# A change to a kernel

A Trainium2 kernel in Tile for eight cores. Each change is traced through the code before it is run; then its result is given, and at the end why.

## The inputs

From the reference program:

~~~python
D_MODEL = 1024
BATCH = 1
SEQ = 512
DEPTH = 4
N_MIXERS = 3
ATTN_HEADS = 16
ATTN_KV_HEADS = 2
ATTN_GROUP = ATTN_HEADS // ATTN_KV_HEADS
HEAD_DIM = 64
WINDOW = 128
QKV_DIM = (ATTN_HEADS + 2 * ATTN_KV_HEADS) * HEAD_DIM
CONV_WIDTH = 31
HGRN_EXPAND = 128
HGRN_HEADS = D_MODEL // HGRN_EXPAND
HGRN_KDIM = HGRN_EXPAND
HGRN_VDIM = D_MODEL // HGRN_HEADS
FORGET_DIM = HGRN_HEADS * HGRN_KDIM
HGRN_CHUNK = 64
D_FF = 4 * D_MODEL
NORM_EPS = 1e-6
N_ATTN_LAYERS = (DEPTH + 2) // 3
N_CONV_LAYERS = (DEPTH + 1) // 3
N_HGRN_LAYERS = DEPTH // 3
kernel_name = "hybrid_swa_conformer_hgrn2_trunk"
_drawn_inputs = setup_float32
def setup_float32(seed: int = 0) -> dict:
    key = jax.random.key(0)
    ks = jax.random.split(key, 24)
    nrm = lambda k, shape, s: jax.random.normal(k, shape, jnp.float32) * s
    D = D_MODEL
    return {
        "x": nrm(ks[0], (BATCH, SEQ, D), 1.0),
        "attn_w_qkv": nrm(ks[1], (N_ATTN_LAYERS, D, QKV_DIM), D ** -0.5),
        "attn_sinks": nrm(ks[2], (N_ATTN_LAYERS, ATTN_HEADS), 0.5),
        "attn_w_o": nrm(ks[3], (N_ATTN_LAYERS, ATTN_HEADS * HEAD_DIM, D), (ATTN_HEADS * HEAD_DIM) ** -0.5),
        "conv_w_pw1": nrm(ks[4], (N_CONV_LAYERS, D, 2 * D), D ** -0.5),
        "conv_b_pw1": nrm(ks[5], (N_CONV_LAYERS, 2 * D), 0.02),
        "conv_w_dw": nrm(ks[6], (N_CONV_LAYERS, CONV_WIDTH, D), CONV_WIDTH ** -0.5),
        "conv_b_dw": nrm(ks[7], (N_CONV_LAYERS, D), 0.02),
        "conv_ln_g": 1.0 + nrm(ks[8], (N_CONV_LAYERS, D), 0.02),
        "conv_ln_b": nrm(ks[9], (N_CONV_LAYERS, D), 0.02),
        "conv_w_pw2": nrm(ks[10], (N_CONV_LAYERS, D, D), D ** -0.5),
        "conv_b_pw2": nrm(ks[11], (N_CONV_LAYERS, D), 0.02),
        "hgrn_w_qfig": nrm(ks[12], (N_HGRN_LAYERS, D, 2 * FORGET_DIM + 2 * D), D ** -0.5),
        "hgrn_lower_bounds": nrm(ks[13], (DEPTH, FORGET_DIM), 0.1),
        "hgrn_norm_g": 1.0 + nrm(ks[14], (N_HGRN_LAYERS, D), 0.02),
        "hgrn_w_o": nrm(ks[15], (N_HGRN_LAYERS, D, D), D ** -0.5),
        "norm_mixer": 1.0 + nrm(ks[16], (DEPTH, D), 0.02),
        "norm_mlp": 1.0 + nrm(ks[17], (DEPTH, D), 0.02),
        "mlp_w1": nrm(ks[18], (DEPTH, D, D_FF), D ** -0.5),
        "mlp_w2": nrm(ks[19], (DEPTH, D_FF, D), D_FF ** -0.5),
        "final_norm": 1.0 + nrm(ks[20], (D,), 0.02),
    }
def setup_float32(seed=0):
    import zlib
    import numpy as np
    out = dict(_drawn_inputs(seed))
    spreads = {}
    factors = {'conv_b_pw1': 19.442,
     'conv_b_dw': 15.77,
     'conv_ln_g': 47.592,
     'conv_ln_b': 46.51,
     'conv_b_pw2': 27.377,
     'hgrn_lower_bounds': 8.0,
     'hgrn_norm_g': 31.217,
     'norm_mixer': 3.382,
     'final_norm': 25.106,
     'attn_sinks': 4.074,
     'norm_mlp': 3.638}
    for name, (base, spread) in spreads.items():
        noise = np.random.default_rng([zlib.crc32(name.encode()), seed]).standard_normal(out[name].shape)
        drawn = base * np.exp(spread * noise) if base else spread * noise
        out[name] = __import__('jax').numpy.asarray(drawn.astype(out[name].dtype))
    for name, factor in factors.items():
        out[name] = (out[name] * factor).astype(out[name].dtype)
    return out
def setup_inputs():
    return {k: jnp.asarray(v).astype(jnp.bfloat16) for k, v in setup_float32(0).items()}
~~~

## The kernel

This version passes the check below. Parts that the changes do not touch are left out, as marked.

~~~python
import math
import numpy as np
from concourse import mybir
import concourse.bass as bass
import concourse.tile as tile
AX = ("core_a", "core_b", "hbm")
BF = mybir.dt.bfloat16
F32 = mybir.dt.float32
ACT = mybir.ActivationFunctionType
ALU = mybir.AluOpType
NL = 4
EPS = 1e-6
GROUP = [list(range(8))]
AG = "R p f -> S p R f"
A2A = "R p S f -> S p R f"
NS = 4
T = 128
FFLOOR = math.exp(-9.7)
def input_shard_spec():
    return {
        "mlp_w1": (None, None, AX),
        "mlp_w2": (None, AX, None),
# ... lines 23 to 36 left out
def alibi_table():
    q = np.arange(128)[:, None]
    s = np.arange(256)[None, :]
    dist = 128 + q - s
    ok = (dist >= 0) & (dist < 128)
    t = np.zeros((8, 128, 512), np.float32)
    for h in range(16):
        slope = np.float32(2.0 ** (-8.0 * (h + 1) / 16))
        t[h // 2, :, (h % 2) * 256:(h % 2 + 1) * 256] = np.where(ok, -slope * dist.astype(np.float32), -1e30)
    return t
def bf_consts():
    import ml_dtypes
    c = np.zeros((128, 516), np.float32)
    c[:, 0:128] = np.eye(128)
    s = np.arange(128)[:, None]
    t = np.arange(128)[None, :]
    c[:, 128:256] = (s // 32 == t // 32) & (s <= t)
    c[:, 256:384] = 1.0 / 1024
    c[:, 384:512] = 1.0
    c[:, 512:516] = np.arange(128)[:, None] // 32 == np.arange(4)[None, :]
    return c.astype(ml_dtypes.bfloat16)
BIAS = 4.0
WARM = 11
def span(ap):
    es = mybir.dt.size(ap.dtype)
    ps, pn = ap.ap[0]
    off = ap.offset
    p0, f0 = off // ps, off % ps
    ext = sum((n - 1) * abs(st) for st, n in list(ap.ap)[1:])
    return ap.name, p0, p0 + pn, f0 * es, (f0 + ext + 1) * es
def cols(ap):
    n = 1
    for d in list(ap.shape)[1:]:
        n *= d
    return n
def in_psum(ap):
    return ap.space == bass.MemoryType.PSUM
class Op:
    __slots__ = ("i", "opts", "deps", "users", "s", "prio", "start", "done", "eng", "kind", "dur", "ndep", "ready", "inst", "rel", "after", "first")
class Plan:
    def __init__(self):
        self.ops, self.acc, self.s = [], {}, 0
    def add(self, opts, w, r, kind="op", dur=0.0, rel=0.0):
        o = Op()
        o.i, o.opts, o.s, o.kind, o.dur, o.rel = len(self.ops), opts, self.s, kind, dur, rel
        o.users, o.inst, o.after, o.first = [], None, [], False
        deps = {}
        pe = "pe" in opts
        for aps, wr in ((r, False), (w, True)):
            for ap in aps:
                n, p0, p1, f0, f1 = span(ap)
                bank = in_psum(ap)
                for (q0, q1, g0, g1, i, iw) in self.acc.get(n, ()):
                    hit = p0 < q1 and q0 < p1 and f0 < g1 and g0 < f1 or bank and pe != ("pe" in self.ops[i].opts)
                    if (wr or iw) and hit and i != o.i:
                        if kind == "load" and self.ops[i].kind == "load":
                            deps.update((d, True) for d in self.ops[i].deps)
                        else:
                            deps[i] = True
        for aps, wr in ((r, False), (w, True)):
            for ap in aps:
                n, p0, p1, f0, f1 = span(ap)
                lst = self.acc.setdefault(n, [])
                if wr:
                    lst[:] = [x for x in lst if not (p0 <= x[0] and x[1] <= p1 and f0 <= x[2] and x[3] <= f1)]
                lst.append((p0, p1, f0, f1, o.i, wr))
        o.deps = sorted(deps)
        for d in o.deps:
            self.ops[d].users.append(o.i)
        self.ops.append(o)
        return o
    @staticmethod
    def lat(a, b):
        if a.kind in ("send", "load"):
            return 0.0
        if a.eng == "pe":
            return 0.0 if b == "pe" else 0.2
        return 0.14
    def schedule(self):
        ops = self.ops
        for o in reversed(ops):
            c = min(c for c, _ in o.opts.values())
            tail = max((ops[u].prio for u in o.users), default=0.0)
            o.prio = c + tail + {"send": 0.7 + o.dur, "load": 2.0 + o.dur}.get(o.kind, 0.15)
            if o.first:
                o.prio = 1e4 - o.i
        for o in ops:
            o.ndep, o.ready = len(o.deps), o.rel
        free = {e: 0.0 for e in ("pe", "act", "dve", "pool", "sp")}
        pend = {e: [] for e in free}
        dma = 0.0
        for o in ops:
            if not o.ndep:
                for e in o.opts:
                    pend[e].append(o)
        order = []
        rank = lambda o: o.prio + BIAS * (NS - 1 - o.s)
        while len(order) < len(ops):
            best = None
            for e, lst in pend.items():
                if lst:
                    lst[:] = [o for o in lst if o.start is None] if e in ("act", "dve") else lst
                if not lst:
                    continue
                t = max(free[e], min(o.ready + o.opts[e][0] * 0.0 for o in lst))
                if best is None or t < best[0]:
                    best = (t, e)
            t, e = best
            o = max((o for o in pend[e] if o.ready <= t + 1e-9), key=rank)
            pend[e].remove(o)
            c = o.opts[e][0]
            o.start, o.eng = t, e
            free[e] = t + c
            o.done = t + c
            if o.kind == "send":
                dma = max(dma, t + c + 0.37) + o.dur
                o.done = dma + 0.3
            elif o.kind == "load":
                dma = max(dma, t + 1.4) + o.dur
                o.done = dma + 0.6
            order.append(o)
            for u in o.users:
                v = ops[u]
                v.ndep -= 1
                if not v.ndep:
                    v.ready = v.rel
                    for e2 in v.opts:
                        pend[e2].append(v)
                    for d in v.deps:
                        a = ops[d]
                        v.ready = max(v.ready, a.done + (0.14 if len(v.opts) > 1 and a.eng != "pe" and a.kind == "op" else self.lat(a, e2)))
        self.length = max(o.done for o in ops)
        return sorted(order, key=lambda o: (o.start, o.i))
class K:
    def __init__(self, tc, ins, outs):
        self.tc, self.nc, self.ins, self.out = tc, tc.nc, ins, outs[0]
    def run(self):
        tc = self.tc
        with (
            tc.sbuf_pool(name="per", bufs=1) as per,
            tc.psum_pool(name="ps", bufs=1) as ps,
            tc.manual_schedule(),
        ):
            self.per, self.psp = per, ps
            self.tiles, self.plan = {}, Plan()
            self.body()
    def p(self, shape, dt, name):
        if name not in self.tiles:
            self.tiles[name] = self.per.tile(shape, dt, name=name)
        return self.tiles[name]
    w = p
    def mm(self, lst, r, w):
        nc = self.nc
        cost = 0.0
        for out, l, rh, st, sp in lst:
            cost += cols(rh) * (4 if rh.dtype == F32 else 1) / 1950
        def fn():
            for out, l, rh, st, sp in lst:
                i = nc.tensor.matmul(out, lhsT=l, rhs=rh, start=st, stop=sp)
                if not hasattr(fn,'f'): fn.f = i.ins.name
            return i
        return self.plan.add({"pe": (cost, fn)}, w, r)
    def tr(self, out, in_, ident):
        return self.plan.add({"pe": (0.07, lambda: self.nc.tensor.transpose(out, in_, ident))}, [out], [in_, ident])
    def act(self, out, in_, func, bias=None, scale=None, accum=None):
        kw = {k: v for k, v in (("bias", bias), ("scale", scale), ("accum_out", accum)) if v is not None}
        isap = lambda v: v is not None and not isinstance(v, float)
        cost = cols(out) / 1200 + 0.09 + 0.093 * sum(map(isap, (scale,))) + (0.05 if isap(bias) else 0) + (0.093 if accum is not None else 0)
        r = [in_] + [v for v in (bias, scale) if isap(v)]
        return self.plan.add({"act": (cost, lambda: self.nc.scalar.activation(out, in_, func, **kw))}, [out] + ([accum] if accum is not None else []), r)
    def dve_cost(self, out, ins, kind):
        n = cols(out)
        if any(in_psum(a) for a in ins + [out]):
            rate = 1
        else:
            b16 = all(a.dtype == BF for a in ins + [out])
            rate = {"ts": 4 if b16 else 2, "tt": 2 if b16 else 1, "stt": 1}[kind]
        return n / 960 / rate + 0.07
    def tt(self, out, a, b, op):
        return self.plan.add({"dve": (self.dve_cost(out, [a, b], "tt"), lambda: self.nc.vector.tensor_tensor(out, a, b, op=op))}, [out], [a, b])
    def stt(self, out, a, sc, b, op0, op1):
        r = [a, b] + ([] if isinstance(sc, float) else [sc])
        return self.plan.add({"dve": (self.dve_cost(out, [a, b], "stt") + 0.06, lambda: self.nc.vector.scalar_tensor_tensor(out, a, sc, b, op0=op0, op1=op1))}, [out], r)
    def ts(self, out, a, s1, s2, op0, op1=None):
        aps = [v for v in (s1, s2) if v is not None and not isinstance(v, float)]
        kw = {} if op1 is None else {"op1": op1}
        return self.plan.add({"dve": (self.dve_cost(out, [a], "ts") + 0.06 * len(aps), lambda: self.nc.vector.tensor_scalar(out, a, s1, s2, op0=op0, **kw))}, [out], [a] + aps)
    def dve(self, cost, fn, w, r):
        return self.plan.add({"dve": (cost, fn)}, w, r)
    def copy(self, out, in_, scale=None):
        nc = self.nc
        ap = scale is not None
        c_act = cols(out) / 1200 + 0.09 + (0.093 if ap else 0)
        c_dve = self.dve_cost(out, [in_], "ts") + (0.06 if ap else 0)
        f_act = (lambda: nc.scalar.activation(out, in_, ACT.Copy, scale=scale)) if ap else (lambda: nc.scalar.activation(out, in_, ACT.Copy))
        f_dve = (lambda: nc.vector.tensor_scalar(out, in_, scale, None, op0=ALU.mult)) if ap else (lambda: nc.vector.tensor_copy(out, in_))
        return self.plan.add({"act": (c_act, f_act), "dve": (c_dve, f_dve)}, [out], [in_] + ([scale] if ap else []))
    def memset(self, ap, v):
        return self.plan.add({"dve": (cols(ap) / 960 + 0.02, lambda: self.nc.vector.memset(ap, v))}, [ap], [])
    def load(self, out, in_, dur, eng="sp", rel=0.0):
        q = {"sp": self.nc.sync, "act": self.nc.scalar}[eng]
        return self.plan.add({eng: (max(0.57, dur) if eng == "sp" else 0.6, lambda: q.dma_start(out=out, in_=in_))}, [out], [], "load", dur, rel)
    def send(self, dst, src, pat, rearr=False, hold=None, join=None):
        k = self.used if join is None else self.held
        self.used += join is None
        kw = {"rearrange": pat} if rearr else {"repeat": pat}
        nb = 1
        for d in dst.shape:
            nb *= d
        dur = nb * mybir.dt.size(dst.dtype) / 360e3 + 0.01
        def fn():
            sem = self.slots[k]
            inc = self.cc.remote_dma_broadcast_einops(dst, src, remote_sem=sem, **kw)
            if hold is not None:
                hold.extend([k, inc, dst])
            elif join is not None:
                self.cc.wait_inc(sem, inc + join[1], acquire=[dst, join[2]])
            else:
                self.cc.wait_inc(sem, inc, acquire=[dst])
        if hold is not None:
            self.joined, self.held = dst, k
        return self.plan.add({"pool": (0.1, fn)}, [dst] if join is None else [dst, self.joined], [src], "send", dur)
    def proj(self, out, w, c0, c1, act):
        self.mm([(out, w[:, b, c0:c1], act[:, b, :], b == 0, b == 7) for b in range(8)], [w[:, :, c0:c1], act[:]], [out])
    def proj_tok(self, out, w, c0, c1, act):
        self.mm([(out, act[:, b, :], w[:, b, c0:c1], b == 0, b == 7) for b in range(8)], [w[:, :, c0:c1], act[:]], [out])
    def one(self, out, l, rh):
        self.mm([(out, l, rh, True, True)], [l, rh], [out])
    def setup(self):
        nc, ins = self.nc, self.ins
# ... lines 267 to 269 left out
        self.load(self.xt[0][:], xv[0], 0.73, "act")
        eye = nc.inline_tensor(consts[:, 0:128].copy())
        self.eye = self.p([128, 128], BF, "eye")
        self.load(self.eye[:], eye[:, :], 0.2, "act")
        self.ident = self.eye[:]
        pr0 = self.p([8, 128], BF, "pr0")
        self.load(pr0[:], ins["norm_mixer"][0, :].rearrange("(b f) -> b f", f=128), 0.05, "act")
# ... lines 277 to 285 left out
        pr1 = self.p([9, 128], BF, "pr1")
        self.plan.add({"act": (1.3, lambda: nc.scalar.add_instruction(mybir.InstLoadActFuncSet(name=nc.get_next_instruction_name(), act_func_set_id=6, engine=mybir.EngineType.Activation, ins=[], outs=[])))}, [], [])
        self.wq = {j: (self.p([128, 8, 128], BF, "wq"), self.p([128, 8, 128], BF, "wkv")) for j in range(2)}
        self.wo = {l: self.p([128, 8, 128], BF, f"wo{l % 2}") for l in range(NL)}
        self.w1 = {l: self.p([128, 8, 512], BF, f"w1{l % 2}") for l in range(NL)}
        self.w2 = {l: self.p([128, 4, 1024], BF, f"w2{l % 2}") for l in range(NL)}
        self.diag = self.p([128, 32, 128], BF, "dq")
        self.wqfig = self.diag[:].rearrange("p (b c) f -> p b (c f)", b=8)
        self.wpw1 = self.p([128, 8, 256], BF, "wpw1")
        self.load_mixer(0)
# ... lines 296 to 302 left out
        self.load(self.alibi[:], ab[bass.ds(pid, 1), :, :].rearrange("o p (h s) -> p (o h) s", h=2), 0.73)
        self.load(self.xt[3][:], xv[3], 0.73)
        self.load(self.x_own[:], ins["x"][0].rearrange("(n p) f -> p n f", p=128)[:, :, bass.ds(pid * 128, 128)], 0.7)
        self.load(pr1[0:4, :], ins["norm_mixer"][:, bass.ds(pid * 128, 128)], 0.05)
        self.load(pr1[4:8, :], ins["norm_mlp"][:, :], 0.05)
        self.load(pr1[8:9, :], ins["final_norm"][:].unsqueeze(0), 0.05)
        self.load_tail(0)
        self.load(self.cb[:], cb[:, :], 0.4)
        for o in self.plan.ops:
            if o.kind == "load":
                o.first = True
        self.epsc = self.p([128, 1], F32, "epsc")
        self.memset(self.epsc[:], EPS)
        self.kvT = [self.p([128, 512], (F32, BF)[j], f"kvT{j}") for j in range(2)]
        self.memset(self.kvT[0][64:128, :], 0.0)
        self.vx = [self.p([128, T], BF, f"vx{k}") for k in range(NS)]
        self.vt = self.p([128, NS, 192], BF, "vt")
        self.qT = [[self.p([128, 2, T], (F32, BF)[j], f"qT{k}{j}") for k in range(NS)] for j in range(2)]
        for k in range(NS):
            self.memset(self.qT[0][k][64:128, :, :], 0.0)
            self.memset(self.vx[k][0:64, :], 0.0)
        self.memset(self.vt[:], 0.0)
        self.onesf = self.p([128, 128], F32, "onesf")
        self.memset(self.onesf[:], 1.0)
        self.sinkf = self.p([128, 4], F32, "sinkf")
        xo = [self.p([128, 8, T], BF, f"xo{s}") for s in range(NS)]
        self.xb = [dict(o=xo[s], a=xo[s], m=self.p([128, 8, T], BF, f"xm{s}"), n=self.p([128, 8, T], BF, f"xn{s}")) for s in range(NS)]
        self.xr = [dict(m=self.p([128, T], BF, f"rm{s}"), n=self.p([128, T], BF, f"rn{s}")) for s in range(NS)]
        self.xc = [self.p([128, 2 * T], F32, f"xc{s}") for s in range(NS)]
        self.zeroed = []
        for s in range(NS):
            self.zeroed.append([self.memset(z[:], 0.0) for z in (self.xr[s]["m"], self.xr[s]["n"], self.xc[s])])
        self.copy(self.sinkf[:], self.sinkb[:])
        self.hres = [self.p([128, T], F32, f"hres{s}") for s in range(NS)]
        self.bk = [[self.psp.tile([128, 512], F32, name=f"bk{s}{k}") for k in range(2)] for s in range(NS)]
        pt = self.bk[0][1][:].bitcast(BF)
        self.g0 = self.p([128, 8], F32, "g0")
        self.tr(pt[:, 0:8], pr0[:], self.ident[0:8, 0:8])
        self.copy(self.g0[:], pt[:, 0:8])
        self.g = self.p([128, 9], F32, "g")
        self.pr1 = pr1
        u = self.p([128, 30 + 512], BF, "u")
        self.memset(u[:], 0.0)
        for k in range(WARM):
            self.one(self.bk[3][1][:], u[:, 0:128], u[:, 0:512])
            self.plan.ops[-1].first = True
    def setup_late(self):
        nc, V, ins, pid = self.nc, self.nc.vector, self.ins, self.pid
        pr2 = self.p([42, 128], BF, "pr2")
        for k, n in enumerate(["conv_b_dw", "conv_ln_g", "conv_ln_b", "conv_b_pw2", "hgrn_norm_g"]):
            self.load(pr2[k:k + 1, :], ins[n][0:1, :], 0.02, rel=14.0)
        self.load(pr2[5:9, :], ins["hgrn_lower_bounds"][:, :], 0.02, rel=14.0)
        for k in range(2):
            self.load(pr2[9 + k:10 + k, :], ins["conv_b_pw1"][0:1, bass.ds(pid * 128 + 1024 * k, 128)], 0.02, rel=14.0)
        self.load(pr2[11:42, :], ins["conv_w_dw"][0], 0.02, rel=14.0)
        for k in range(NS):
            self.memset(self.qT[1][k][64:128, :, :], 0.0)
        self.u = self.tiles["u"]
        self.kti = [self.p([128, 4, 4, 32], BF, f"kti{k}") for k in range(NS)]
        self.lf = [self.p([128, 4, 33], F32, f"lf{k}") for k in range(NS)]
        for k in range(NS):
            self.memset(self.kti[k][:], 0.0)
            self.memset(self.lf[k][:, :, 0:1], 0.0)
        self.bpad = [self.p([128, 4, 33], F32, f"bpad{k}") for k in range(NS)]
# ... lines 367 to 373 left out
        pt = self.bk[0][1][:].bitcast(BF)
        self.tr(pt[:, 0:42], pr2[:], self.ident[0:42, 0:42])
        self.c2 = self.p([128, 42], F32, "c2")
        c2 = self.c2
        self.copy(c2[:], pt[:, 0:42])
        self.d2 = self.p([128, 8], F32, "d2")
        d2 = self.d2
        self.ts(d2[:, 3:4], c2[:, 4:5], 128 ** -0.5, None, ALU.mult)
        lm = self.p([128, 8], F32, "lm")
        self.dve(0.08, lambda: V.tensor_reduce(lm[:, 0:1], c2[:, 5:9], axis=mybir.AxisListType.X, op=ALU.max), [lm[:, 0:1]], [c2[:, 5:9]])
        self.ts(lm[:, 1:2], lm[:, 0:1], -1.0, None, ALU.mult)
        self.act(lm[:, 2:6], c2[:, 5:9], ACT.Exp, bias=lm[:, 1:2], accum=lm[:, 6:7])
        self.dve(0.08, lambda: V.reciprocal(lm[:, 6:7], lm[:, 6:7]), [lm[:, 6:7]], [lm[:, 6:7]])
        self.tt(lm[:, 7:8], lm[:, 3:4], lm[:, 4:5], ALU.add)
        self.tt(lm[:, 7:8], lm[:, 7:8], lm[:, 6:7], ALU.mult)
        self.copy(d2[:, 4:5], lm[:, 7:8])
        self.ts(d2[:, 5:6], lm[:, 7:8], -1.0, 1.0, ALU.mult, ALU.add)
        self.ts(d2[:, 6:7], lm[:, 7:8], -1.0, FFLOOR, ALU.mult, ALU.add)
        for k in range(31):
            self.copy(self.diag[:, k, :], self.ident, scale=c2[:, 11 + k:12 + k])
    def load_mixer(self, l):
        ins, pid = self.ins, self.pid
        view = lambda ap: ap.rearrange("(b p) f -> p b f", p=128)
        rel = (0.0, 18.0, 55.0, 85.0)[l]
        if l % 3 == 0:
            src, wq = ins["attn_w_qkv"][l // 3], self.wq[l // 3]
            for w, lo, n, off, d in ((wq[0], 0, 128, pid * 128, 1.46), (wq[1], 0, 64, self.pid64 + 1024, 0.73), (wq[1], 64, 64, self.pid64 + 1152, 0.73)):
                self.load(w[:, :, lo:lo + n], view(src[:, bass.ds(off, n)]), d, rel=rel)
        else:
            src, w, n = (ins["conv_w_pw1"][0], self.wpw1[:], 2) if l == 1 else (ins["hgrn_w_qfig"][0], self.wqfig, 4)
            for k in range(n):
                self.load(w[:, :, 128 * k:128 * k + 128], view(src[:, bass.ds(pid * 128 + 1024 * k, 128)]), 1.46, rel=rel)
    def load_tail(self, l):
        ins = self.ins
        view = lambda ap: ap.rearrange("(b p) f -> p b f", p=128)
        rel = (0.0, 22.0, 60.0, 90.0)[l]
        src = (ins["attn_w_o"][0], ins["conv_w_pw2"][0], ins["hgrn_w_o"][0], ins["attn_w_o"][1])[l]
        for k in range(2):
            self.load(self.wo[l][:, 4 * k:4 * k + 4, :], view(src)[:, 4 * k:4 * k + 4, :], 0.73, rel=rel)
        v1, v2 = view(ins["mlp_w1"][l]), view(ins["mlp_w2"][l])
        for k in range(4):
            self.load(self.w1[l][:, 2 * k:2 * k + 2, :], v1[:, 2 * k:2 * k + 2, :], 0.73, rel=rel)
        for k in range(4):
            self.load(self.w2[l][:, k:k + 1, :], v2[:, k:k + 1, :], 0.73, rel=rel)
    def make_row(self, s, reg, dst, hold=None):
        sq = self.w([128, T], BF, f"sq{s}")
        self.act(sq[:], self.hres[s][:], ACT.Square)
        self.one(reg, self.ones, sq[:])
        row = self.w([1, T], BF, f"row{s}")
        self.copy(row[:], reg[0:1, :])
        self.send(dst[0:8, :], row[:], "R p f -> S (R p) f", hold=hold)
    def rstd_bc(self, s, rows, power, reg):
        self.one(reg, self.o1024, rows[:])
        r = self.w([128, T], F32, f"rstd{s}")
        self.act(r[:], reg, ACT.Ln, bias=self.epsc[:])
        self.act(r[:], r[:], ACT.Exp, scale=power)
        return r
    def rstd_col(self, s, rows, reg):
        if rows is not None:
            self.one(reg, rows[:], self.o1024[:, 0:1])
        r = self.w([128, 1], F32, f"rstdc{s}")
        self.act(r[:], reg, ACT.Ln, bias=self.epsc[:])
        self.act(r[:], r[:], ACT.Exp, scale=-0.5)
        return r
    def sigmoid(self, out, x):
        self.act(out, x, ACT.Exp, scale=-1.0)
        self.act(out, out, ACT.Ln, bias=1.0)
        self.act(out, out, ACT.Exp, scale=-1.0)
    def attn(self, j, s, act, rows):
        nc = self.nc
        V = nc.vector
# ... lines 445 to 498 left out
        u, c2 = self.u, self.c2
# ... lines 500 to 506 left out
        th = self.w([128, T], F32, f"th{s}")
# ... lines 508 to 523 left out
        m2 = self.w([128, T], F32, f"m2{s}")
# ... lines 525 to 534 left out
        th = self.w([128, T], F32, f"th{s}")
# ... lines 536 to 539 left out
    def hgrn(self, s, act, rows):
        V = self.nc.vector
# ... lines 542 to 550 left out
        qfs = self.w([128, 3 * T], F32, f"qfs{s}")
        th = self.w([128, 4, T], F32, f"part{s}")
# ... lines 553 to 556 left out
        self.copy(vt[:], b0[:, 384:512], scale=rc[:])
        self.sigmoid(th[:, 1, :], th[:, 1, :])
        x = self.w([128, T], F32, f"gs{s}")
        self.ts(x[:], th[:, 1, :], d2[:, 5:6], d2[:, 6:7], ALU.mult, ALU.max)
        lf = self.lf[s]
        self.act(lf[:, :, 1:33], x[:].rearrange("p (c t) -> p c t", t=32), ACT.Ln, bias=d2[:, 4:5])
        bp = self.bpad[s]
        fl = lambda a: a.rearrange("p c t -> p (c t)")
        self.dve(0.34, lambda: V.tensor_tensor_scan(fl(bp[:]), fl(self.smask[:]), fl(lf[:]), 0.0, op0=ALU.mult, op1=ALU.add), [bp[:]], [self.smask[:], lf[:]])
        k = self.w([128, T], F32, f"as{s}")
        self.ts(k[:], x[:], -1.0, d2[:, 5:6], ALU.mult, ALU.add)
        k3 = k[:].rearrange("p (c t) -> p c t", t=32)
        ch = lambda a: a[:].rearrange("p (c t) -> p c t", t=32)
        el = self.w([128, T], F32, f"th{s}")
        self.tt(ch(el), bp[:, :, 32:33].broadcast_to([128, 4, 32]), bp[:, :, 1:33], ALU.subtract)
        self.act(el[:], el[:], ACT.Exp)
        kl = self.w([128, T], BF, f"hkl{s}")
        self.tt(kl[:], k[:], el[:], ALU.mult)
        e0 = self.w([128, T], F32, f"z{s}")
        self.act(ch(e0), bp[:, :, 1:33], ACT.Exp)
        vm = self.w([128, 4, 128], BF, f"vm{s}")
        vb, cbc = vt[:].unsqueeze(1).broadcast_to([128, 4, 128]), self.chot.unsqueeze(2).broadcast_to([128, 4, 128])
        self.dve(0.6, lambda: V.tensor_tensor(vm[:], vb, cbc, op=ALU.mult), [vm[:]], [vt[:], self.chot])
        pt = b1[:].bitcast(BF)[:, 512:640]
        self.tr(pt, kl[:], self.ident)
        klT = self.w([128, 128], BF, f"hklT{s}")
        self.copy(klT[:], pt)
        self.one(b0[:], klT[:], vm[:].rearrange("p c v -> p (c v)"))
        for c in range(4):
            g = 4 * s + c
            src = b0[:, 128 * c:128 * c + 128]
            if g == 15:
                break
            if g == 0:
                self.copy(self.S[0][:], src)
            else:
                self.stt(self.S[g % 2][:], self.S[(g - 1) % 2][:], e0[:, 32 * c + 31:32 * c + 32], src, ALU.mult, ALU.add)
            self.copy(self.Sb[:, g + 1, :], self.S[g % 2][:])
        kti = self.kti[s]
        ek = self.w([128, 4, 4, 32], F32, f"hek{s % 2}")
        for i in range(4):
            m = 8 * (i + 1)
            self.tt(ek[:, i, :, 0:m], bp[:, :, 8 * i:8 * i + 1].broadcast_to([128, 4, m]), bp[:, :, 1:1 + m], ALU.subtract)
            self.act(ek[:, i, :, 0:m], ek[:, i, :, 0:m], ACT.Exp)
            self.tt(kti[:, i, :, 0:m], k3[:, :, 0:m], ek[:, i, :, 0:m], ALU.mult)
        e1 = self.w([128, T], F32, f"he1{s}")
        e14 = e1[:].rearrange("p (c i t) -> p c i t", c=4, i=4)
        self.tt(e14, bp[:, :, 1:33].rearrange("p c (i t) -> p c i t", i=4),
                bp[:, :, 0:32].rearrange("p c (i t) -> p c i t", i=4)[:, :, :, 0:1].broadcast_to([128, 4, 4, 8]), ALU.subtract)
        self.act(e1[:], e1[:], ACT.Exp)
        self.sigmoid(th[:, 0, :], th[:, 0, :])
        q = self.w([128, T], F32, f"m2{s}")
        self.tt(q[:], th[:, 0, :], qfs[:, 0:T], ALU.mult)
        qt = self.w([128, T], BF, f"hqt{s}")
        self.tt(qt[:], q[:], e1[:], ALU.mult)
        qb = self.w([128, T], BF, f"hqb{s}")
        self.tt(qb[:], q[:], e0[:], ALU.mult)
        at = b1[:, 0:128]
        atn = at.rearrange("p (c i t) -> p c i t", c=4, i=4)
        self.mm([(atn[:, :, i, :], kti[:, i, :, :].rearrange("p c t -> p (c t)"), ch(qt)[:, :, 8 * i:8 * i + 8], True, True) for i in range(4)],
                [kti[:], qt[:]], [at])
        ats = self.w([128, 128], BF, f"hat{s}")
        self.stt(ats[:], at, 1e30, self.cmask, ALU.min, ALU.mult)
        op = b1[:, 384:512]
        cs = [c for c in range(4) if 4 * s + c > 0]
        self.mm([(op, vt[:], ats[:], True, False)] + [(op[:, 32 * c:32 * c + 32], self.Sb[:, 4 * s + c, :], qb[:, 32 * c:32 * c + 32], False, c == 3) for c in cs],
                [vt[:], ats[:], self.Sb[:, 4 * s + cs[0]:4 * s + 4, :], qb[:]], [op])
        sq = self.w([128, T], BF, f"sq{s}")
        self.act(sq[:], op, ACT.Square, scale=1.0 / 128)
        pr = b0[:, 128:256]
        self.one(pr, self.ones, sq[:])
        rs = self.w([128, T], F32, f"rstd{s}")
        self.act(rs[:], pr, ACT.Ln, bias=self.epsc[:])
        self.act(rs[:], rs[:], ACT.Exp, scale=-0.5)
        self.sigmoid(th[:, 2, :], th[:, 2, :])
        sg = self.w([128, T], F32, f"hsg{s}")
        self.tt(sg[:], th[:, 2, :], qfs[:, 2 * T:3 * T], ALU.mult)
        self.tt(sg[:], sg[:], rs[:], ALU.mult)
        oT = self.w([128, T], BF, f"oT{s}")
        self.stt(oT[:], op, d2[:, 3:4], sg[:], ALU.mult, ALU.mult)
        self.send(self.xb[s]["o"][:], oT[:], AG)
    def start(self, s):
        b0, b1 = self.bk[s]
        xt, xn = self.xt[s], self.xb[s]["n"]
        pt = b0[:].bitcast(BF)
        for k in range(8):
            self.tr(pt[:, 128 * k:128 * k + 128], xt[:, 128 * k:128 * k + 128], self.ident)
        for k in range(2):
            p3 = pt[:, 512 * k:512 * k + 512].rearrange("p (b t) -> p b t", t=T)
            self.tt(xn[:, 4 * k:4 * k + 4, :], p3, self.g0[:, 4 * k:4 * k + 4].unsqueeze(2).broadcast_to([128, 4, T]), ALU.mult)
        junk = self.w([128, 4, T], F32, f"part{s}")[:].rearrange("p a t -> p (a t)").bitcast(BF)
        ss = self.w([128, 2], F32, f"ss{s}")
        self.act(junk, xt[:], ACT.Square, accum=ss[:, 0:1])
        self.act(ss[:, 1:2], ss[:, 0:1], ACT.Ln, bias=self.epsc[:], scale=1.0 / 1024)
        self.act(ss[:, 1:2], ss[:, 1:2], ACT.Exp, scale=-0.5)
        dgf = self.w([128, T], F32, f"z{s}")
        self.copy(dgf[:], self.ident, scale=ss[:, 1:2])
    def first_rstd(self, s):
        reg = self.bk[s][1][:, 0:T]
        self.one(reg, self.onesf[:], self.tiles[f"z{s}"][:])
        r = self.w([128, T], F32, f"rstd{s}")
        self.copy(r[:], reg)
        return r
    def residual(self, s):
        if s == 0:
            pt = self.bk[0][0][:].bitcast(BF)[:, 880:889]
            self.tr(pt, self.pr1[:], self.ident[0:9, 0:9])
            self.copy(self.g[:], pt)
        pt = self.bk[s][0][:].bitcast(BF)[:, 896:1024]
        self.tr(pt, self.x_own[:, s, :], self.ident)
        self.copy(self.hres[s][:], pt)
    def layer(self, l, s):
        xb, xr, h = self.xb[s], self.xr[s], self.hres[s]
        b0, b1 = self.bk[s]
        (lambda *a: self.attn(l // 3, *a), self.conv, self.hgrn, lambda *a: self.attn(l // 3, *a))[l](s, xb["n"], xr["n"] if l else None)
        if l == 0:
            self.residual(s)
        if l == 1:
            self.ts(h[:], h[:], self.c2[:, 3:4], None, ALU.add)
        hp = self.w([128, T], F32, f"hp{s}")
        self.copy(hp[:], h[:], scale=self.g[:, 4 + l:5 + l])
        y = b1[:, 256:384]
        self.proj(y, self.wo[l], 0, 128, xb["o"])
        hg = self.w([128, T], BF, f"hg{s}")
        self.stt(hg[:], y, self.g[:, 4 + l:5 + l], hp[:], ALU.mult, ALU.add)
        self.send(xb["m"][:], hg[:], AG)
        self.tt(h[:], y, h[:], ALU.add)
        hold = []
        self.make_row(s, b1[:, 384:512], xr["m"], hold)
        rl = self.w([128, 4 * T], BF, f"rl{s}")
        r = self.w([128, 4, T], BF, f"r{s}")
        for m2 in range(2):
            for m in (2 * m2, 2 * m2 + 1):
                self.proj((b0, b1)[m2][:, T * (m % 2):T * (m % 2) + T], self.w1[l], T * m, T * m + T, xb["m"])
            zz, rr = (b0, b1)[m2][:, 0:2 * T], rl[:, 2 * T * m2:2 * T * m2 + 2 * T]
            self.plan.add({"act": (0.31, lambda rr=rr, zz=zz: self.nc.scalar.activation(rr, zz, ACT.Relu)),
                           "dve": (0.34, lambda rr=rr, zz=zz: self.nc.vector.tensor_scalar(rr, zz, 0.0, None, op0=ALU.max))}, [rr], [zz])
            self.tt(r[:, 2 * m2:2 * m2 + 2, :].rearrange("p a t -> p (a t)"), rr, rr, ALU.mult)
        parts = self.w([128, 4, T], F32, f"part{s}")[:].rearrange("p a t -> p (a t)").bitcast(BF).rearrange("p (a t) -> p a t", t=T)
        for o4 in range(2):
            z = (b0, b1)[o4]
            self.mm([(z[:, 128 * o:128 * o + 128], self.w2[l][:, b, (4 * o4 + o) * 128:(4 * o4 + o) * 128 + 128], r[:, b, :], b == 0, b == 3) for o in range(4) for b in range(4)],
                    [self.w2[l][:, :, 512 * o4:512 * o4 + 512], r[:]], [z[:]])
            for k in range(2):
                self.copy(parts[:, 4 * o4 + 2 * k:4 * o4 + 2 * k + 2, :].rearrange("p a t -> p (a t)"), z[:, 256 * k:256 * k + 256])
        self.send(xb["a"][:], parts, A2A, True, join=hold)
        gc = l + 1 if l < NL - 1 else 8
        r2 = self.rstd_bc(s, xr["m"], -1.0, b1[:, 0:T])
        hp = self.w([128, T], F32, f"hp{s}")
        self.copy(hp[:], h[:], scale=self.g[:, gc:gc + 1])
        y = b0[:, 128:256]
        self.mm([(y, self.ident, xb["a"][:, b, :], b == 0, b == 7) for b in range(8)], [self.ident, xb["a"][:]], [y])
        t = self.w([128, T], F32, f"ms{s}")
        self.tt(t[:], y, r2[:], ALU.mult)
        hg = self.w([128, T], BF, f"hg{s}")
        self.stt(hg[:], t[:], self.g[:, gc:gc + 1], hp[:], ALU.mult, ALU.add)
        if l < NL - 1:
            self.send(xb["n"][:], hg[:], AG)
        self.tt(h[:], h[:], t[:], ALU.add)
        if l == NL - 1:
            pt = b1[:].bitcast(BF)[:, 0:128]
            self.tr(pt, hg[:], self.ident)
            ht = self.w([128, T], BF, f"oT{s}")
            self.copy(ht[:], pt)
            self.send(xb["n"][:], ht[:], AG)
        self.make_row(s, b1[:, 256:384], xr["n"])
    def finish(self, s):
        xb, xr = self.xb[s], self.xr[s]
        rc = self.rstd_col(s, xr["n"], self.bk[s][1][:, 0:1])
        o = self.xt[s][:].rearrange("p (r f) -> p r f", f=128)
        src = xb["n"]
        for k in range(2):
            self.copy(o[:, 4 * k:4 * k + 4, :], src[:, 4 * k:4 * k + 4, :], scale=rc[:])
        dst = self.out[0, T * s:T * s + T, :]
        self.plan.add({"sp": (0.6, lambda: self.nc.sync.dma_start(out=dst, in_=self.xt[s][:]))}, [], [o], "load", 0.73)
    def body(self):
        pl = self.plan
        self.used = 0
        self.setup()
# ... lines 736 to 757 left out
        with self.tc.collective(replica_groups=GROUP, shared_outs=bufs, sems=self.used) as cc:
            self.cc, self.slots = cc, list(cc.sems)
            anchor = None
            for o in order:
# ... lines 762 to 765 left out
                for z in o.after:
                    self.tc.add_manual_dep(o.inst.ins, z.inst.ins.name, mybir.DependencyInfo(mybir.DependencyClass.Sync, mybir.DependencyReason.DATA), reason="zeroed")
                if o.kind == "load" and o.rel > 0 and anchor is not None:
                    self.tc.add_manual_dep(o.inst.ins, anchor.ins.name, mybir.DependencyInfo(mybir.DependencyClass.Sync, mybir.DependencyReason.DATA), reason="pace")
                if o.eng == "pe":
                    anchor = o.inst
def kernel(tc, ins, outs):
    K(tc, ins, outs).run()
~~~

## The check

Each version is built for the chip and then run in the instruction-level simulator with its race detector on. The run must end, and the outputs must be finite and agree with the reference within bounds. A version can fail by a data race, a semaphore race, a deadlock, NaN or inf, wrong values, a read of memory that it has not written, or a refusal by the build. The simulator fills memory that was never written with NaN and refuses most reads of bytes that still belong to an earlier tile. Tile gives a tile its slot at its first write; tiles of one tag take their slots in the order in which the code first writes them, while other ready work may be reordered; a deadlock over slots is found when the kernel is built. The race detector takes semaphore waits and drains, with what follows from them, as order. Queue order serves between TensorE's matmuls and transposes, except in the row-tile case below; on another engine it does not order a compute instruction's write after an earlier compute instruction's read, whatever the distance. It also counts as data races, when nothing orders them, two engines on one PSUM bank and 32-partition quadrant, reads included; two matmuls from different row tiles of one tiling mode into one bank and quadrant; and two Pool instructions in which different Q7 cores both read or both write the same 16 partitions, the cores being counted from each operand's start partition. A wait on an engine's compute instruction covers its earlier compute instructions. Most reads of SBUF or PSUM bytes last written under another tensor's name are refused, padding included.

## Change 1, to the kernel above

~~~diff
--- before.py
+++ after.py
@@ -134,15 +134,17 @@
         while len(order) < len(ops):
             best = None
             for e, lst in pend.items():
-                if lst:
-                    lst[:] = [o for o in lst if o.start is None] if e in ("act", "dve") else lst
+                lst[:] = [o for o in lst if o.start is None]
                 if not lst:
                     continue
-                t = max(free[e], min(o.ready + o.opts[e][0] * 0.0 for o in lst))
-                if best is None or t < best[0]:
-                    best = (t, e)
-            t, e = best
-            o = max((o for o in pend[e] if o.ready <= t + 1e-9), key=rank)
+                t = max(free[e], min(o.ready for o in lst))
+                if best is not None and t >= best[0]:
+                    continue
+                fit = [o for o in lst if o.ready <= t + 1e-9]
+                fit = [o for o in fit if len(o.opts) == 1 or all(max(free[f], o.ready) + o.opts[f][0] >= t + o.opts[e][0] - 1e-9 for f in o.opts)]
+                if fit:
+                    best = (t, e, max(fit, key=rank))
+            t, e, o = best
             pend[e].remove(o)
             c = o.opts[e][0]
             o.start, o.eng = t, e
@@ -231,11 +233,22 @@
         f_act = (lambda: nc.scalar.activation(out, in_, ACT.Copy, scale=scale)) if ap else (lambda: nc.scalar.activation(out, in_, ACT.Copy))
         f_dve = (lambda: nc.vector.tensor_scalar(out, in_, scale, None, op0=ALU.mult)) if ap else (lambda: nc.vector.tensor_copy(out, in_))
         return self.plan.add({"act": (c_act, f_act), "dve": (c_dve, f_dve)}, [out], [in_] + ([scale] if ap else []))
-    def memset(self, ap, v):
-        return self.plan.add({"dve": (cols(ap) / 960 + 0.02, lambda: self.nc.vector.memset(ap, v))}, [ap], [])
+    def memset(self, ap, v, first=False):
+        if first:
+            return self.plan.add({"dve": (cols(ap) / 1920 + 0.02, lambda: self.nc.vector.memset(ap, v))}, [ap], [])
+        return self.plan.add({"pool": (cols(ap) / 1200 + 0.04, lambda: self.nc.gpsimd.memset(ap, v))}, [ap], [])
+    def tt2(self, out, a, b, op):
+        n = cols(out)
+        return self.plan.add({"dve": (self.dve_cost(out, [a, b], "tt"), lambda: self.nc.vector.tensor_tensor(out, a, b, op=op)),
+                              "pool": (n / 480 + 0.15, lambda: self.nc.gpsimd.tensor_tensor(out, a, b, op=op))}, [out], [a, b])
+    def prescale(self, out, h, g):
+        o = self.copy(out, h, scale=g)
+        gb = g.broadcast_to([128, cols(out)])
+        o.opts["pool"] = (cols(out) / 480 + 0.15, lambda: self.nc.gpsimd.tensor_tensor(out, h, gb, op=ALU.mult))
+        return o
     def load(self, out, in_, dur, eng="sp", rel=0.0):
         q = {"sp": self.nc.sync, "act": self.nc.scalar}[eng]
-        return self.plan.add({eng: (max(0.57, dur) if eng == "sp" else 0.6, lambda: q.dma_start(out=out, in_=in_))}, [out], [], "load", dur, rel)
+        return self.plan.add({eng: ((max(0.57, dur) if not rel else 2 * dur) if eng == "sp" else 0.6, lambda: q.dma_start(out=out, in_=in_))}, [out], [], "load", dur, rel)
     def send(self, dst, src, pat, rearr=False, hold=None, join=None):
         k = self.used if join is None else self.held
         self.used += join is None
@@ -312,7 +325,7 @@
             if o.kind == "load":
                 o.first = True
         self.epsc = self.p([128, 1], F32, "epsc")
-        self.memset(self.epsc[:], EPS)
+        self.memset(self.epsc[:], EPS, True)
         self.kvT = [self.p([128, 512], (F32, BF)[j], f"kvT{j}") for j in range(2)]
         self.memset(self.kvT[0][64:128, :], 0.0)
         self.vx = [self.p([128, T], BF, f"vx{k}") for k in range(NS)]
@@ -323,7 +336,7 @@
             self.memset(self.vx[k][0:64, :], 0.0)
         self.memset(self.vt[:], 0.0)
         self.onesf = self.p([128, 128], F32, "onesf")
-        self.memset(self.onesf[:], 1.0)
+        self.memset(self.onesf[:], 1.0, True)
         self.sinkf = self.p([128, 4], F32, "sinkf")
         xo = [self.p([128, 8, T], BF, f"xo{s}") for s in range(NS)]
         self.xb = [dict(o=xo[s], a=xo[s], m=self.p([128, 8, T], BF, f"xm{s}"), n=self.p([128, 8, T], BF, f"xn{s}")) for s in range(NS)]
@@ -342,7 +355,7 @@
         self.g = self.p([128, 9], F32, "g")
         self.pr1 = pr1
         u = self.p([128, 30 + 512], BF, "u")
-        self.memset(u[:], 0.0)
+        self.memset(u[:], 0.0, True)
         for k in range(WARM):
             self.one(self.bk[3][1][:], u[:, 0:128], u[:, 0:512])
             self.plan.ops[-1].first = True
@@ -389,8 +402,10 @@
         self.copy(d2[:, 4:5], lm[:, 7:8])
         self.ts(d2[:, 5:6], lm[:, 7:8], -1.0, 1.0, ALU.mult, ALU.add)
         self.ts(d2[:, 6:7], lm[:, 7:8], -1.0, FFLOOR, ALU.mult, ALU.add)
-        for k in range(31):
-            self.copy(self.diag[:, k, :], self.ident, scale=c2[:, 11 + k:12 + k])
+        for k in range(0, 31, 2):
+            n = min(2, 31 - k)
+            out, a, b = self.diag[:, k:k + n, :], self.ident.unsqueeze(1).broadcast_to([128, n, 128]), c2[:, 11 + k:11 + k + n].unsqueeze(2).broadcast_to([128, n, 128])
+            self.plan.add({"pool": (n * 128 / 480 + 0.15, lambda out=out, a=a, b=b: self.nc.gpsimd.tensor_tensor(out, a, b, op=ALU.mult))}, [out], [self.ident, c2[:]])
     def load_mixer(self, l):
         ins, pid = self.ins, self.pid
         view = lambda ap: ap.rearrange("(b p) f -> p b f", p=128)
@@ -596,21 +611,21 @@
         ek = self.w([128, 4, 4, 32], F32, f"hek{s % 2}")
         for i in range(4):
             m = 8 * (i + 1)
-            self.tt(ek[:, i, :, 0:m], bp[:, :, 8 * i:8 * i + 1].broadcast_to([128, 4, m]), bp[:, :, 1:1 + m], ALU.subtract)
+            self.tt2(ek[:, i, :, 0:m], bp[:, :, 8 * i:8 * i + 1].broadcast_to([128, 4, m]), bp[:, :, 1:1 + m], ALU.subtract)
             self.act(ek[:, i, :, 0:m], ek[:, i, :, 0:m], ACT.Exp)
-            self.tt(kti[:, i, :, 0:m], k3[:, :, 0:m], ek[:, i, :, 0:m], ALU.mult)
+            self.tt2(kti[:, i, :, 0:m], k3[:, :, 0:m], ek[:, i, :, 0:m], ALU.mult)
         e1 = self.w([128, T], F32, f"he1{s}")
         e14 = e1[:].rearrange("p (c i t) -> p c i t", c=4, i=4)
-        self.tt(e14, bp[:, :, 1:33].rearrange("p c (i t) -> p c i t", i=4),
+        self.tt2(e14, bp[:, :, 1:33].rearrange("p c (i t) -> p c i t", i=4),
                 bp[:, :, 0:32].rearrange("p c (i t) -> p c i t", i=4)[:, :, :, 0:1].broadcast_to([128, 4, 4, 8]), ALU.subtract)
         self.act(e1[:], e1[:], ACT.Exp)
         self.sigmoid(th[:, 0, :], th[:, 0, :])
         q = self.w([128, T], F32, f"m2{s}")
-        self.tt(q[:], th[:, 0, :], qfs[:, 0:T], ALU.mult)
+        self.tt2(q[:], th[:, 0, :], qfs[:, 0:T], ALU.mult)
         qt = self.w([128, T], BF, f"hqt{s}")
         self.tt(qt[:], q[:], e1[:], ALU.mult)
         qb = self.w([128, T], BF, f"hqb{s}")
-        self.tt(qb[:], q[:], e0[:], ALU.mult)
+        self.tt2(qb[:], q[:], e0[:], ALU.mult)
         at = b1[:, 0:128]
         atn = at.rearrange("p (c i t) -> p c i t", c=4, i=4)
         self.mm([(atn[:, :, i, :], kti[:, i, :, :].rearrange("p c t -> p (c t)"), ch(qt)[:, :, 8 * i:8 * i + 8], True, True) for i in range(4)],
@@ -630,7 +645,7 @@
         self.act(rs[:], rs[:], ACT.Exp, scale=-0.5)
         self.sigmoid(th[:, 2, :], th[:, 2, :])
         sg = self.w([128, T], F32, f"hsg{s}")
-        self.tt(sg[:], th[:, 2, :], qfs[:, 2 * T:3 * T], ALU.mult)
+        self.tt2(sg[:], th[:, 2, :], qfs[:, 2 * T:3 * T], ALU.mult)
         self.tt(sg[:], sg[:], rs[:], ALU.mult)
         oT = self.w([128, T], BF, f"oT{s}")
         self.stt(oT[:], op, d2[:, 3:4], sg[:], ALU.mult, ALU.mult)
@@ -674,7 +689,7 @@
         if l == 1:
             self.ts(h[:], h[:], self.c2[:, 3:4], None, ALU.add)
         hp = self.w([128, T], F32, f"hp{s}")
-        self.copy(hp[:], h[:], scale=self.g[:, 4 + l:5 + l])
+        self.prescale(hp[:], h[:], self.g[:, 4 + l:5 + l])
         y = b1[:, 256:384]
         self.proj(y, self.wo[l], 0, 128, xb["o"])
         hg = self.w([128, T], BF, f"hg{s}")
@@ -689,9 +704,11 @@
             for m in (2 * m2, 2 * m2 + 1):
                 self.proj((b0, b1)[m2][:, T * (m % 2):T * (m % 2) + T], self.w1[l], T * m, T * m + T, xb["m"])
             zz, rr = (b0, b1)[m2][:, 0:2 * T], rl[:, 2 * T * m2:2 * T * m2 + 2 * T]
-            self.plan.add({"act": (0.31, lambda rr=rr, zz=zz: self.nc.scalar.activation(rr, zz, ACT.Relu)),
+            r2 = r[:, 2 * m2:2 * m2 + 2, :].rearrange("p a t -> p (a t)")
+            self.plan.add({"act": (0.27, lambda rr=rr, zz=zz: self.nc.scalar.activation(rr, zz, ACT.Relu)),
                            "dve": (0.34, lambda rr=rr, zz=zz: self.nc.vector.tensor_scalar(rr, zz, 0.0, None, op0=ALU.max))}, [rr], [zz])
-            self.tt(r[:, 2 * m2:2 * m2 + 2, :].rearrange("p a t -> p (a t)"), rr, rr, ALU.mult)
+            self.plan.add({"act": (0.27, lambda rr=rr, r2=r2: self.nc.scalar.activation(r2, rr, ACT.Square)),
+                           "dve": (0.2, lambda rr=rr, r2=r2: self.nc.vector.tensor_tensor(r2, rr, rr, op=ALU.mult))}, [r2], [rr])
         parts = self.w([128, 4, T], F32, f"part{s}")[:].rearrange("p a t -> p (a t)").bitcast(BF).rearrange("p (a t) -> p a t", t=T)
         for o4 in range(2):
             z = (b0, b1)[o4]
@@ -703,7 +720,7 @@
         gc = l + 1 if l < NL - 1 else 8
         r2 = self.rstd_bc(s, xr["m"], -1.0, b1[:, 0:T])
         hp = self.w([128, T], F32, f"hp{s}")
-        self.copy(hp[:], h[:], scale=self.g[:, gc:gc + 1])
+        self.prescale(hp[:], h[:], self.g[:, gc:gc + 1])
         y = b0[:, 128:256]
         self.mm([(y, self.ident, xb["a"][:, b, :], b == 0, b == 7) for b in range(8)], [self.ident, xb["a"][:]], [y])
         t = self.w([128, T], F32, f"ms{s}")
~~~

### Trace

1. The hunks in order.
   - `schedule`: the pick loop now drops started ops on every engine, and a multi-engine op is taken only where it finishes first.
   - `memset`: goes to Pool unless `first=True`. New `tt2` (DVE or Pool). New `prescale`, which adds a Pool option to a `copy`. `load` cost changes.
   - `epsc`, `onesf`, `u`: memsets stay on DVE.
   - `diag`: 31 scaled copies become 16 Pool `tensor_tensor` ops, two taps at a time.
   - hgrn: `ek`, `kti`, `e1`, `q`, `qb` and the first `sg` product may run on Pool.
   - layer: both `hp` scalings use `prescale`, and the square of `rr` may run on ACT.
   - No tile, tag, PSUM bank or semaphore is added.

2. Scheduler: can `best` stay `None`, or an op be taken twice? Take the earliest-ready pending op and the engine e minimising `max(free[f], o.ready) + o.opts[f][0]`. On that engine `min(o.ready)` is this op's, so t equals `max(free[e], o.ready)`, and the `all(...)` test holds. Its `fit` is therefore non-empty. An op taken on ACT stays in the DVE and Pool lists until `lst[:] = [o for o in lst if o.start is None]` drops it, which now covers Pool too. The printed `add` does not set `start`; the old ACT/DVE filter read the same slot, so any initialisation sits in the left-out body lines and concerns all ops alike. A single-option op passes by `len(o.opts) == 1`. This closes.

3. Does the reordering lose data dependencies? The emitted order is sorted by `(o.start, o.i)`. A user enters `pend` only when `ndep` reaches 0, with `ready` at least each producer's `done`, so it starts no earlier. All costs are positive. Tile adds the semaphores from the emitted accesses, whichever engine was chosen.

4. Legality of Pool operands. `diag[:, k:k+n, :]` is bf16 SBUF, `ident` is bf16 SBUF and `c2` is fp32 SBUF. First trip k=0, n=2, scalars 11:13. Middle trip k=14, scalars 25:27. Last trip k=30, n=1, scalars 41:42, and `c2` has 42 columns. Taps 0 to 30 are each written once. `ek[:, i, :, 0:m]` runs m=8, 16, 24, 32 on SBUF, and `e14` is [128,4,4,8], three free dims. In `prescale`, `h`, `g` and `hp` are SBUF fp32. No Pool operand is in PSUM, which the Trainium skill's PSUM page forbids to GpSimd.

5. The ACT square: `rr` and `r2` are bound as lambda defaults, so the later `r2 = self.rstd_bc(...)` cannot disturb them. Square already runs in `make_row` under the loaded table. `rr` is after Relu, and `r` is written in halves 0:2 and 2:4. The values agree.

6. Values on Pool: `h * gb` with `gb` broadcast gives the same product as the scaled copy. `kti` columns beyond m stay zero from the memset, and the mult writes 0:m. `kti` and its memset overlap in bytes, so the Plan records the dependency and Tile waits. The cores agree too, since both start at partition 0.

7. Zeroed rows: can a peer's row arrive before the memset? `xr`'s memset is now on Pool, and `z` in `o.after` still gets a Sync manual dep. Which op carries `after` stands in left-out lines. Locally, `make_row`'s send writes `dst[0:8, :]`, which overlaps the memset, so the Plan orders it. Early memsets are ready at 0 and total a few microseconds, before any send could be ready. Nothing printed shows a fault.

8. Pool against Pool: which cores write which partitions? Before the change no elementwise work ran on Pool in the printed lines; now memsets of different start partitions do.
   - `self.memset(self.kvT[0][64:128, :], 0.0)` starts at partition 64.
   - `self.memset(self.qT[0][k][64:128, :, :], 0.0)` also starts at 64, for k = 0..3.
   - `self.memset(self.vx[k][0:64, :], 0.0)` starts at 0 and covers 64 partitions.
   - `self.memset(self.vt[:], 0.0)` starts at 0 and covers 128, as do `xr`, `xc` and later `kti` and `lf`.

   Under the check, cores are counted from each operand's start partition. For `kvT[0][64:128]`, core 0 writes 64–79, core 1 80–95, core 2 96–111 and core 3 112–127. For `vt[:]`, core 4 writes 64–79 and core 7 writes 112–127. Different cores thus both write partitions 64–79.

9. Does anything order those two? The memsets pass an empty read list, and their outputs are different tiles, so `acc` yields no dependency. Tile sees no shared bytes either. The Trainium skill's GPSIMD page says consecutive Pool instructions are no barrier between Q7 cores: a core starts the next instruction when its own share is done. That page gives core k partitions 16k to 16k+15, a fixed mapping under which the pair would be harmless; the check counts from the start partition instead, and that is what the detector applies.

10. Must the bytes overlap for the rule? It also names two reads, which never conflict over a value, so it reads as a rule about the 16 partitions and not about bytes, like the PSUM bank rule beside it. Under that reading the pair fails unless something orders it: all these memsets are ready at 0 and run back to back on Pool, mixing starts 64 and 0. If only overlapping bytes count, the half-tile memsets meet no other printed Pool write to `kvT`, `qT` or `vx`, and the suspicion falls away; the attn lines that fill the other halves are left out.

11. Same-engine WAR on Pool: `ek` under `hek{s % 2}` is rewritten by slice s+2 after the `kti` product read it. Both may run on Pool, but the Plan and Tile both see the overlap in bytes, so Tile waits.

12. Weighing. Scheduler, dtypes, shapes, taps and values all close. The one surviving suspicion is the mix of start-64 and start-0 Pool memsets, with no wait found between them, if the partition rule is taken as worded. The doubt is whether the detector asks for shared bytes. The forecast is a data race among Pool memsets, with a pass as the alternative.

Verdict before the run: it fails with a data race (chance of passing: 40 in 100).

### Result

The version passed the check.

## Why change 1 passed

A near version was refused by the build:

~~~text
AssertionError: scalar_tensor_tensor: in0 and in1 cannot both be in PSUM; an instruction reads at most one non-scalar input from PSUM (copy one to SBUF first)
~~~

From that version to this one:

~~~diff
--- before.py
+++ after.py
@@ -706,8 +706,8 @@
             zz, rr = (b0, b1)[m2][:, 0:2 * T], rl[:, 2 * T * m2:2 * T * m2 + 2 * T]
             r2 = r[:, 2 * m2:2 * m2 + 2, :].rearrange("p a t -> p (a t)")
-            def relu_sq(rr=rr, zz=zz, r2=r2):
-                self.nc.scalar.activation(rr, zz, ACT.Relu)
-                return self.nc.scalar.activation(r2, rr, ACT.Square)
-            self.plan.add({"act": (0.62, relu_sq), "dve": (0.4, lambda zz=zz, r2=r2: self.nc.vector.scalar_tensor_tensor(r2, zz, 0.0, zz, op0=ALU.max, op1=ALU.mult))}, [r2, rr], [zz])
+            self.plan.add({"act": (0.27, lambda rr=rr, zz=zz: self.nc.scalar.activation(rr, zz, ACT.Relu)),
+                           "dve": (0.34, lambda rr=rr, zz=zz: self.nc.vector.tensor_scalar(rr, zz, 0.0, None, op0=ALU.max))}, [rr], [zz])
+            self.plan.add({"act": (0.27, lambda rr=rr, r2=r2: self.nc.scalar.activation(r2, rr, ACT.Square)),
+                           "dve": (0.2, lambda rr=rr, r2=r2: self.nc.vector.tensor_tensor(r2, rr, rr, op=ALU.mult))}, [r2], [rr])
         parts = self.w([128, 4, T], F32, f"part{s}")[:].rearrange("p a t -> p (a t)").bitcast(BF).rearrange("p (a t) -> p a t", t=T)
         for o4 in range(2):
~~~

The rule comes from the message: an instruction reads at most one non-scalar input from PSUM. The Trainium skill's PSUM page agrees and adds that on trn2 a second PSUM input reads as zeros without an error.

The place closest to breaking is the squared ReLU. `zz` is a slice of `b0` or `b1`, so it lies in PSUM. The near version's DVE option was `scalar_tensor_tensor(r2, zz, 0.0, zz, ...)`, with `in0` and `in1` both `zz`. The builder raised exactly that assertion. The message names that instruction, so DVE was picked at least once there.

This version splits the work. `tensor_scalar(rr, zz, 0.0, None, op0=ALU.max)` reads PSUM once and writes `rr`, a slice of the SBUF tile `rl`. Then `tensor_tensor(r2, rr, rr, op=ALU.mult)`, or ACT's Square, reads SBUF alone. Any mix of engines for the two ops is therefore legal, and the `[rr]` lists order the square after the ReLU.

The new Pool work holds as well. The printed memsets that start at partition 64 and those that start at 0 write different tiles, so they share no bytes; that alone does not meet the partition rule, so with the pass something likely orders them. The printed Pool arithmetic covers all 128 partitions from partition 0.

The trace in hindsight. Step 10 read the rule as one "about the 16 partitions and not about bytes", which is how the check words it. Step 9 had already found that the outputs are "different tiles". `kvT[0][64:128, :]` and `vt[:]` share no byte, and the version passed with both memsets on Pool. Step 12 carried the pair into the forecast as unordered; the pass refutes the forecast.

Step 9 mentions a fixed 16k map but rightly keeps to counting from the start partition, which is the real rule.

Step 5 reached the deciding lines but checked only lambda binding, table and values. It never asked how many inputs of the DVE option lie in PSUM. `zz, rr = (b0, b1)[m2][:, 0:2 * T], rl[...]` answers that: one for the ReLU, none for the square.

To carry over. When elementwise work on matmul output is regrouped or given a second engine, count the PSUM tensor inputs of each VectorE option. When memsets move to Pool with different start partitions, check first whether different Q7 cores, counted from each operand's start partition, write the same 16 partitions, and whether anything orders them.
